# A change to a kernel

A Trainium2 kernel in raw Bass. Each change is traced through the code before it is run; then its result is given, and at the end why.

## The inputs

From the reference program:

~~~python
D_MODEL = 1024
BATCH = 1
SEQ = 512
DEPTH = 2
N_META = 16
BLOCK_Q = 128
MIX_WIDTH = D_MODEL // 2
V_HEAD_DIM = 64
MLA_HEADS = MIX_WIDTH // V_HEAD_DIM
QK_NOPE_DIM = 64
QK_ROPE_DIM = 32
QK_HEAD_DIM = QK_NOPE_DIM + QK_ROPE_DIM
Q_LORA_RANK = 3 * D_MODEL // 8
KV_LORA_RANK = D_MODEL // 4
ROPE_BASE = 10000.0
CONV_WIDTH = MIX_WIDTH
CONV_K = 3
S5_WIDTH = MIX_WIDTH
S5_GROUP = 16
S5_GROUPS = S5_WIDTH // S5_GROUP
S5_STATE = 64
N_BRANCH = 3
D_FF = 128 * ((8 * D_MODEL // 3 + 127) // 128)
ALPHA = (2.0 * DEPTH) ** 0.25
BETA = (8.0 * DEPTH) ** -0.25
LN_EPS = 1e-5
RMS_EPS = 1e-6
IN_SPLITS = (Q_LORA_RANK, KV_LORA_RANK, QK_ROPE_DIM, CONV_WIDTH, CONV_WIDTH, CONV_WIDTH, S5_WIDTH, N_BRANCH * D_MODEL)
D_IN = sum(IN_SPLITS)
kernel_name = "hybrid_mla_shortconv_s5_deepnorm_macaron"
~~~

The reference program's inputs, by name, type and shape:

~~~text
x: float32 [1, 512, 1024]
meta: float32 [16, 1024]
ffn1_w_gate: float32 [2, 1024, 2816]
ffn1_w_up: float32 [2, 1024, 2816]
ffn1_w_down: float32 [2, 2816, 1024]
ln1_g: float32 [2, 1024]
ln1_b: float32 [2, 1024]
w_in: float32 [2, 1024, 5792]
mla_q_norm_g: float32 [2, 384]
mla_w_uq: float32 [2, 384, 768]
mla_kv_norm_g: float32 [2, 256]
mla_w_ukv: float32 [2, 256, 1024]
mla_w_o: float32 [2, 512, 1024]
conv_w: float32 [2, 3, 512]
conv_b: float32 [2, 512]
conv_w_out: float32 [2, 512, 1024]
s5_a_re: float32 [2, 32, 64]
s5_a_im: float32 [2, 32, 64]
s5_log_dt: float32 [2, 32]
s5_b_re: float32 [2, 32, 64, 16]
s5_b_im: float32 [2, 32, 64, 16]
s5_c_re: float32 [2, 32, 16, 64]
s5_c_im: float32 [2, 32, 16, 64]
s5_d: float32 [2, 32, 16]
s5_w_glu: float32 [2, 512, 512]
s5_b_glu: float32 [2, 512]
s5_w_out: float32 [2, 512, 1024]
w_o: float32 [2, 1024, 1024]
ln2_g: float32 [2, 1024]
ln2_b: float32 [2, 1024]
ffn2_w_gate: float32 [2, 1024, 2816]
ffn2_w_up: float32 [2, 1024, 2816]
ffn2_w_down: float32 [2, 2816, 1024]
ln3_g: float32 [2, 1024]
ln3_b: float32 [2, 1024]
~~~

## The kernel

This version passes the check below. Parts that the changes do not touch are left out, as marked.

~~~python
import numpy as np
import concourse.bass as bass
from concourse import mybir
from contextlib import ExitStack
P = 128
D_MODEL, SEQ, DEPTH, N_META = 1024, 512, 2, 16
L = SEQ + N_META
HALF = L // 2
TB = 3
TOK = HALF // TB
SUM_AT = 272
MIX = D_MODEL // 2
HEADS, NOPE, ROPE, VDIM = 8, 64, 32, 64
# ... lines 14 to 20 left out
KD, NF, MT = D_MODEL // P, D_FF // P, MIX // P
TC = 8
# ... lines 23 to 25 left out
QT = [(i * P, min(P, L - i * P)) for i in range((L + P - 1) // P)]
NQ = len(QT)
# ... lines 28 to 36 left out
SLOTS = 4
RAW = 2
STATES_AT = 8
AHEAD = SLOTS - 1
PARTS = [(0, 6), (6, 8), (14, 8)]
PART_AT = [sum(2 * nf + KD for _, nf in PARTS[:n]) for n in range(len(PARTS))]
FFN_CH = 2 * NF + len(PARTS) * KD
WHOLE = KD // 2
# ... lines 45 to 50 stand in the diff
B_CONV = B_M1 + N_M1
B_V = B_CONV + 3 * MT
B_GLU = B_V + 2
B_HEAD = B_GLU + MT
B_MERGE = B_HEAD + 4 * HEADS
B_WO = B_MERGE + 4 * KD
B_FFN2 = B_WO + KD
CH = B_FFN2 + FFN_CH
# ... lines 59 to 80 left out
        self.eng, self.sem, self.base, self.per_layer = eng, sem, layer * per_layer, per_layer
# ... lines 82 to 99 left out
def build(nc, t):
# ... lines 101 to 104 left out
    with ctx:
        UNIT = L * 4
        base = (nc.sbuf_base + 31) // 32 * 32
        ctx.enter_context(nc.sbuf_tensor("arena", [P, ARENA_WORDS], f32))
# ... lines 109 to 118 left out
        xh, _ = new("x_hi", [P, KD, L], f32r)
# ... lines 120 to 126 left out
        U = lambda k: m0 + k * UNIT
        stat, stat_off = new("stat", [P, 5, L])
        ident, _ = new("ident", [P, P])
        ones, _ = new("ones", [P, P])
# ... lines 131 to 143 left out
        tok_tmp, _ = new("token_tmp", [P, 2, TB])
# ... lines 145 to 174 left out
        yh = at("s5_y_hi", [P, MT, L], f32r, U(41))
        yl = at("s5_y_lo", [P, MT, L], f32r, U(45))
# ... lines 177 to 182 left out
        slf = at("s5_rest", [P, MT, L], f32, U(28))
        ol = at("att_lo", [P, MT, L], f32r, U(32))
        olf = at("att_rest", [P, MT, L], f32, U(32))
        V = at("v", [P, NQ, HEADS * VDIM], f32, U(36))
        PT = at("probs_T", [P, NQ, L], f32, U(41))
# ... lines 188 to 190 left out
        vb = at("v_head", [P, 2, NQ, VDIM], f32, stat_off + 3 * UNIT)
# ... lines 192 to 196 left out
        ps = ctx.enter_context(nc.psum_tensor("ps", [P, 8, 512], f32))
        pair = lambda k: ps[:, 2 * k:2 * k + 2, 0:HALF]
        two = lambda ap: ap.rearrange("p (h t) -> p h t", h=2)
        HALVES = [slice(0, HALF), slice(HALF, L)]
        def sem(name):
            return ctx.enter_context(nc.semaphore(name))
        w_loaded = [sem(f"w_loaded{s}") for s in range(RAW)]
        w_rounded, w_split, chunk_done = sem("w_rounded"), sem("w_split"), sem("chunk_done")
        const_in, out_written = sem("const_in"), sem("out_written")
        x_ready = [sem("x_ready_a"), sem("x_ready_b")]
# ... lines 207 to 213 stand in the diff
        z_taken, ln_sums, ln_stat = sem("z_taken"), sem("ln_sums"), sem("ln_stat")
        ln_square = sem("ln_square")
# ... lines 216 to 226 left out
            sem("lat_ready"))
        k_zero, k_ready, k_taken, y_ready, y_taken, gelu_done, yh_done, y_split = (
# ... lines 229 to 235 stand in the diff
        s_split, o_split = sem("s_split"), sem("o_split")
        s_done, nb_ready, p_exp, p_ready, t_done, pt_done, pv_done, o_done = (
            sem("s_done"), sem("nb_ready"), sem("p_exp"), sem("p_ready"), sem("t_done"), sem("pt_done"),
# ... lines 239 to 245 stand in the diff
            eng.sem_inc(passed, 1)
        def loop(eng, start, end):
            eng.sem_inc(passed, 1)
            return eng.Fori(start, end)
        def takes_at(l, which, part):
            return l * TAKES + (0, FFN_TAKES, FFN_TAKES + WHOLE)[which] + part * KD
        def done_at(l, c):
            return l * CH + (c + 1 + SLOTS)
        @block.sync
        def _(sp):
            def load(l, c, it_chunks, ncols, src, k):
                wait_apart(sp, w_split, l * CH + it_chunks + (c + 1))
                dst = w_raw[:, c % RAW, 0:ncols].rearrange("p (k m) -> p k m", k=k)
                sp.dma_start(dst, src).then_inc(w_loaded[c % RAW], 16)
            def rows(w, l, r0, nk, c0, nm):
                return w[ds(l, 1), r0:r0 + nk * P, ds(c0, nm)].rearrange("a (k p) m -> p (a k) m", p=P)
            def load_q(l, c, it_chunks, h):
                wait_apart(sp, w_split, l * CH + it_chunks + (c + 1))
                dst = w_raw[:, c % RAW, 0:3 * P].rearrange("p (k m) -> p k m", k=3)
                uq, rot = t["mla_w_uq"], ROPE // 2
                sp.dma_start(dst[:, :, 0:QKD], rows(uq, l, 0, 3, h * QKD, QKD)).then_inc(w_loaded[c % RAW], 16)
# ... lines 267 to 269 left out
            def load_kr(l, c):
                wait_apart(sp, w_split, l * CH + (c + 1))
                dst = w_raw[:, c % RAW, 0:8 * P].rearrange("p (k m) -> p k m", k=KD)
                w_in, rot, at_ = t["w_in"], ROPE // 2, KR_AT + ROPE
                sp.dma_start(dst[:, :, 0:at_], rows(w_in, l, 0, KD, C_KR - KR_AT, at_)).then_inc(w_loaded[c % RAW], 16)
# ... lines 275 to 277 left out
            def ffn(l, b0, wg, wu, wd):
                for (f0, nf), at_ in zip(PARTS, PART_AT):
                    bu, bd = b0 + at_, b0 + at_ + 2 * nf
                    with sp.Fori(0, nf // 2) as i:
                        for j in range(2):
                            for n, w in enumerate((wg, wu)):
                                load(l, bu + 2 * j + n, i * 4, 8 * P, rows(w, l, 0, KD, (i * 2 + (f0 + j)) * P, P), KD)
# ... lines 285 to 291 stand in the diff
                for n, c0 in enumerate([C_U + P * k for k in range(MT)] + [P * k for k in range(5)]):
                    load(l, B_M1 + n, 0, 8 * P, rows(w_in, l, 0, KD, c0, P), KD)
# ... lines 294 to 297 left out
                w_v = t["mla_w_ukv"].rearrange("l r (h s d) -> l r h s d", h=HEADS, s=2)
# ... lines 299 to 323 left out
            for h, t0 in enumerate((N_META, HALF)):
                t1 = (h + 1) * HALF
                for k in range(KD):
                    sp.wait_ge(ln_out[h], (DEPTH - 1 if h == 0 else 3 * DEPTH - 1) * KD + k + 1)
                    sp.dma_start(t["out"][k * P:(k + 1) * P, t0 - N_META:t1 - N_META], z[:, k, t0:t1]).then_inc(out_written, 16)
            sp.wait_ge(out_written, 32 * KD)
        @block.gpsimd
        def _(pool):
# ... lines 332 to 357 left out
            pool.sem_inc(w_split, RAW)
# ... lines 359 to 375 left out
        def _(pe):
            pe.sem_inc(chunk_done, SLOTS)
            pe.sem_inc(t_done, 2)
# ... lines 379 to 382 left out
            def product(out, c, k0, hi, lo, n_tiles, first, last, m=P, at=0, split=None, halves=(0, 1), behind_first=None):
                s = c % SLOTS
                for n, (w, x) in enumerate(((w_hi, hi), (w_hi, lo), (w_lo, hi))):
# ... lines 386 to 389 left out
                    for k in range(n_tiles):
                        cols = slice((at + k) * m, (at + k + 1) * m)
                        for h in halves:
                            ins = nc.tensor.matmul(out[0:m, h], w[:, s, cols], x[:, k0 + k, HALVES[h]],
                                                   start=first and k == 0 and n == 0,
                                                   stop=last and k == n_tiles - 1 and n == 2)
                return ins
            def by_tiles(l, outs, c, hi, lo, ready, n0, nk=KD, halves=(0, 1), free=(), at_tile=None, then=None):
                for k in range(nk):
                    if k == at_tile:
                        then()
# ... lines 401 to 407 stand in the diff
                        for n, (w, x) in enumerate(((w_hi, hi), (w_hi, lo), (w_lo, hi))):
                            if k == 0 and n == 2:
                                split_ready(l, c + j)
                            for h in halves:
                                ins = nc.tensor.matmul(out[:, h], w[:, (c + j) % SLOTS, k * P:(k + 1) * P],
                                                       x[:, k, HALVES[h]],
                                                       start=k == 0 and n == 0, stop=k == nk - 1 and n == 2)
                        if k == nk - 1 and 1 in halves:
                            ins.then_inc(chunk_done, 1)
            def first_products(l, c, x0, n):
                by_tiles(l, [pair(0), pair(1)], c, xh, xl, x_ready[0], x0, halves=(0,),
                         free=[(z_half[1], n * 4 + (7 + j)) for j in range(2)], at_tile=KD - 2,
# ... lines 420 to 427 left out
                for j in (2, 3):
                    product(pair(j), c + j, 0, xh, xl, KD, True, True, halves=(1,)).then_inc(chunk_done, 1)
# ... lines 430 to 433 left out
            def layer_norm_first(l, which):
                n = l * 3 + which
                pe.wait_ge(ln_sums, n * 3 + 2)
                sum_over_features(stat[:, 1], pair(2)).then_inc(ln_stat, 1)
# ... lines 438 to 458 left out
            def last_tiles(l, which, c, hi, lo, nk):
                n = l * 3 + which
                t0 = takes_at(l, which, (len(PARTS) - 1) * (which != 1))
                for h in range(2):
                    for d in range(WHOLE, KD):
# ... lines 464 to 479 left out
                        ins.then_inc(half_done if h == 0 else chunk_done, 1)
# ... lines 481 to 484 left out
            def ffn(l, b0, w):
                x0 = l * 24 + w * 16
                for part, ((f0, nf), at_) in enumerate(zip(PARTS, PART_AT)):
                    bu, bd = b0 + at_, b0 + at_ + 2 * nf
                    n0 = (l * 2 + w) * NF + f0
                    t0 = takes_at(l, 2 * w, part)
                    if part == 0:
                        pe.wait_ge(silu_done, n0 + 2)
                        pe.wait_ge(hid_done, n0 + 2)
# ... lines 494 to 496 left out
                    with loop(pe, 1 if part == 0 else 0, nf // 2) as i:
                        for j in range(2):
                            c = bu + 2 * j
                            rounded(l, c, i * 4)
                            pe.wait_ge(silu_done, n0 + i * 2 + (j + 1))
                            product(pair(2 * j), c, 0, xh, xl, KD, True, True, split=(l, c, i * 4)).then_inc(chunk_done, 1)
                            rounded(l, c + 1, i * 4)
                            pe.wait_ge(z_taken, t0 + 2)
                            pe.wait_ge(hid_done, n0 + i * 2 + (j + 1))
                            product(pair(2 * j + 1), c + 1, 0, xh, xl, KD, True, True, split=(l, c + 1, i * 4)).then_inc(chunk_done, 1)
                    pe.wait_ge(silu_done, n0 + (nf + 1))
                    def down(d, at_loop, hid):
                        c = bd + d
                        pe.wait_ge(z_taken, t0 + at_loop + (d + 1))
                        if hid:
                            split_ready(l, c, at_loop)
                            pe.wait_ge(hid_done, n0 + (nf + 1))
# ... lines 514 to 516 left out
                        else:
                            rounded(l, c, at_loop)
                            product(pair(d % 2), c, 0, gh, gl, nf, True, True, split=(l, c, at_loop)).then_inc(chunk_done, 1)
# ... lines 520 to 527 left out
                    else:
                        pe.wait_ge(silu_done, n0 + (nf + 2))
# ... lines 530 to 544 left out
            def m1(l):
                pe.wait_ge(m1_taken, l * (N_M1 - 1) + SLOTS)
                first_products(l, B_M1, l * 24 + 8, l * 3)
                for n in range(SLOTS, N_M1):
# ... lines 549 to 555 left out
                    product(pair(n % 4), c, 0, xh, xl, KD, True, True, split=(l, c)).then_inc(chunk_done, 1)
# ... lines 557 to 569 left out
            def latent_sums(l):
                for n in range(2):
                    pe.wait_ge(rms_sums, l * 2 + (n + 1))
                    pe.wait_ge(f_taken, l * MT + (3 + n))
                    sum_over_features(stat[:, 3 + n], pair(2 + n)).then_inc(rms_stat, 1)
            def conv(l):
                for n in range(3 * MT):
# ... lines 577 to 588 left out
                    product(pair(CONV_PAIR[n]), c, 0, xh, xl, KD, True, True, split=(l, c)).then_inc(chunk_done, 1)
# ... lines 590 to 602 left out
            def s5_outputs(l):
# ... lines 604 to 606 left out
                for m in range(MT):
# ... lines 608 to 610 left out
                    for j in range(TC):
                        for bank, (lo, up) in enumerate(((0, 4), (4, 8))):
# ... lines 613 to 615 left out
                            nc.tensor.matmul(ps[:, a + bank, (s0 - lo) * NC:4 * NC], K[:, m, j, :],
                                             ug[:, s0 - j:up - j, m, :], start=j == 0, stop=False,
                                             skip_group_check=True)
                    for s in range(TC):
                        for ri in range(2):
                            for q in range(4):
                                p = 4 * m + q
                                ins = nc.tensor.matmul(
                                    ps[32 * q:32 * q + 32, a + s // 4, (s % 4) * NC:(s % 4 + 1) * NC],
                                    cl[:, s, ri, p * 32:(p + 1) * 32], X[:, ri, p, :],
# ... lines 626 to 633 stand in the diff
                pe.wait_ge(conv_taken, l * 3 * MT + 3 * MT)
                for k in range(2):
                    c = B_V + k
                    s = c % SLOTS
                    split_ready(l, c)
# ... lines 639 to 647 stand in the diff
                    split_ready(l, c, i * 8)
                    pe.wait_ge(conv_sig, l * HEADS + i * 2 + b)
                    product(pair(3 - b), c, 0, cqh, cql, 3, True, True).then_inc(chunk_done, 1)
                def make_k(i, b):
                    c = B_HEAD + 4 * b + 1
                    split_ready(l, c, i * 8)
                    pe.wait_ge(conv_mul, l * HEADS + i * 2 + b)
                    product(pair(2 + b), c, 0, kvh3, kvl3, 2, True, True).then_inc(chunk_done, 1)
# ... lines 656 to 660 left out
                def branch(i, b, part):
                    c = B_HEAD + 4 * b + 3
                    if part == 0:
                        split_ready(l, c, i * 8)
                        pe.wait_ge(o_done, l * HEADS + i * 2 + b)
                    return product(pair(3 - b), c, 2 * part, zh, zl, 2, part == 0, part == 1, at=2 * part)
                def scores(h0, b, j):
                    q0, nq = QT[j]
                    if j == 0:
                        pe.wait_ge(q_ready, h0 + (b + 1))
                        pe.wait_ge(k_copied, h0 + (b + 1))
                    if j < NQ - 1:
                        ins = nc.tensor.matmul(ps[:, j % 2, 0:q0 + P], qT[0:QKD, b, q0:q0 + nq],
                                               kT[0:QKD, b, 0:q0 + P], start=True, stop=True)
                    else:
                        for h in range(2):
                            ins = nc.tensor.matmul(ps[0:nq, h, 0:HALF], qT[0:QKD, b, q0:q0 + nq],
                                                   kT[0:QKD, b, h * HALF:(h + 1) * HALF], start=True, stop=True)
                    ins.then_inc(s_done, 1)
                def transposes(h0, b, j):
                    q0, nq = QT[j]
                    buf = (NQ * b + j) % 2
                    wait_apart(pe, p_ready, (h0 + b) * NQ + (j + 1))
                    wait_apart(pe, pt_done, (h0 + b) * NQ + (j + 1))
                    for k in range(j + 1):
                        k0, nk = QT[k]
                        if nk == P:
                            ins = nc.tensor.transpose(ps[:, 2 + buf, k * nq:(k + 1) * nq],
                                                      pr[0:nq, buf, k0:k0 + P], ident[0:nq, 0:nq])
                        else:
                            ins = nc.tensor.matmul(ps[0:nk, 2 + buf, k * nq:(k + 1) * nq],
# ... lines 692 to 715 stand in the diff
                    transposes(h0, b, 0)
                    scores(h0, b, 2)
                    transposes(h0, b, 1)
                    scores(h0, b, 3)
                    gate(i, b, 1).then_inc(chunk_done, 1)
                    transposes(h0, b, 2)
                    branch(i, b, 0)
# ... lines 723 to 740 stand in the diff
                with loop(pe, 0, HEADS // 2 - 1) as i:
                    head(i, 0, i)
                    head(i, 1, i + 1)
# ... lines 744 to 751 stand in the diff
                            n = 2 * b + r
# ... lines 753 to 758 stand in the diff
                            if b == 0:
                                pe.wait_ge((s_split, o_split)[r], l * MT + MT)
                            product(pair(2 * (n % 2) + 1), c + 1, 0, yhi, ylo, MT, True, True, split=(l, c + 1, i * 8)).then_inc(chunk_done, 1)
            def w_o(l):
                pe.wait_ge(merge_mul, l * 2 * KD + (2 * KD + 1))
                by_tiles(l, [pair(0), pair(1)], B_WO, mh, ml, mix_done, l * KD)
                layer_norm_first(l, 1)
                for d in range(2, WHOLE):
                    c = B_WO + d
                    rounded(l, c)
                    pe.wait_ge(z_taken, takes_at(l, 1, 0) + (d + 1))
# ... lines 770 to 775 stand in the diff
                conv(l)
                s5_outputs(l)
# ... lines 778 to 787 left out
        def _(act):
            def ACTV(out, in_, f=ACT.Copy, **kw):
                return nc.scalar.activation(out, in_, f, **kw)
            def round_ahead(l, c, per4=0, i=None, times=1):
                c += AHEAD
                if isinstance(i, int):
                    c, i = c + i * per4 * SLOTS, None
                n = max(COLS[c % CH], COLS[(c + (times - 1) * per4 * SLOTS) % CH])
                v, free = l * (CH // RAW) + (c // RAW + 1), l * CH + (c + 1)
                if i is not None:
                    v, free = v + i * (per4 * SLOTS // RAW), free + i * (per4 * SLOTS)
                act.wait_ge(chunk_done, free)
                act.wait_ge(w_loaded[c % RAW], v * 16)
                ACTV(w_hi[:, c % SLOTS, 0:n], w_raw[:, c % RAW, 0:n]).then_inc(w_rounded, 1)
# ... lines 802 to 814 left out
            def norm_tile(l, which, k, h):
# ... lines 816 to 822 left out
                ACTV(z[:, k, HALVES[1]], z[:, k, HALVES[1]], ACT.Identity, bias=par[:, col:col + 1]).then_inc(ln_out[1], 1)
                act.wait_ge(ln_out[1], n * KD + (k + 1))
                ACTV(xh[:, k, HALVES[1]], z[:, k, HALVES[1]]).then_inc(ln_hi, 1)
# ... lines 826 to 852 left out
            def ffn(l, b0, w):
                def gate(part, i, j, ahead=True):
# ... lines 855 to 858 left out
                    if isinstance(i, int):
                        act.wait_ge(chunk_done, done_at(l, c + 4 * i))
                        dst = glf[:, 2 * i + j]
                    else:
                        act.wait_ge(chunk_done, done_at(l, c) + i * 4)
                        dst = glf[:, ds(i * 2 + j, 1)].rearrange("p a t -> p (a t)")
                    ACTV(two(dst), pair(2 * j), ACT.Silu).then_inc(silu_done, 1)
                    round_ahead(l, c + 1, 1, i, nf // 2)
                gate(0, 0, 0, ahead=False)
                if w == 0:
                    act.wait_ge(s5p_in, l * 16 + 16)
                    ACTV(s5p[:, 2], s5p[:, 2], ACT.Exp).then_inc(dt_done, 1)
                gate(0, 0, 1)
                if w == 0:
# ... lines 873 to 875 left out
                    ACTV(s5p[:, 7], s5p[:, 4], ACT.Sin, scale=0.5).then_inc(trig_done, 1)
# ... lines 877 to 892 left out
            def take_turned(l, n):
                act.wait_ge(lf_turned, l * 8 + (n + 1))
                ACTV(lfT[:, n % 2, 4 * (n // 2):4 * (n // 2) + 4],
                     ps[:, 4 + n % 4, :].rearrange("p (q n) -> p q n", q=4)).then_inc(lf_taken, 1)
            def take_toeplitz(l):
                wait_apart(act, k_zero, l + 1)
                for m in range(MT):
                    act.wait_ge(k_ready, l * MT + (m + 1))
                    for q in range(4):
                        r = slice(32 * q, 32 * q + 32)
                        ACTV(K[r, m, :, r], ps[r, 2 + m, 0:TC * 32].rearrange("p (j o) -> p j o", j=TC)).then_inc(k_taken, 1)
            act.sem_inc(silu_done, 2)
# ... lines 905 to 916 stand in the diff
                act.wait_ge(x_ready[1], l * 24 + 8)
                act.dma_start(par[:], t["par"][ds(l, 1)].rearrange("a p c -> (a p) c")).then_inc(par_in, 16)
# ... lines 919 to 922 left out
                for n in range(N_M1):
# ... lines 924 to 936 left out
                    act.wait_ge(chunk_done, done_at(l, c))
# ... lines 938 to 943 left out
                    elif n < MT + 3:
                        ACTV(two(cqf[:, n - MT]), src).then_inc(m1_taken, 1)
                    else:
                        ACTV(two(kvf[:, n - MT - 3]), src).then_inc(m1_taken, 1)
                act.wait_ge(rms_taken, l + 1)
                ACTV(stat[:, 3:5], stat[:, 3:5], ACT.Sqrt).then_inc(rms_sd, 1)
# ... lines 950 to 953 left out
                for m in range(MT):
                    act.wait_ge(y_taken, l * MT + (m + 1))
                    ACTV(ug[:, :, m], ug[:, :, m], ACT.Gelu_apprx_tanh).then_inc(gelu_done, 1)
                act.wait_ge(kr_done, l + 1)
                for b in range(2):
                    ins = ACTV(kT[64:96, b], kr[64:96])
# ... lines 960 to 978 stand in the diff
                    ACTV(two(qT[0:NOPE, b]), pair(3 - b)[0:NOPE]).then_inc(q_copied, 1)
                def take_k(i, b):
                    c = B_HEAD + 4 * b + 1
                    act.wait_ge(chunk_done, done_at(l, c) + i * 8)
                    ACTV(two(kT[0:NOPE, b]), pair(2 + b)[0:NOPE]).then_inc(k_copied, 1)
                def take_v(i, b):
                    ACTV(vb[:, b], V[:, :, ds((i * 2 + b) * VDIM, VDIM)]).then_inc(vb_done, 1)
                def take_gate(i, b):
                    act.wait_ge(chunk_done, done_at(l, B_HEAD + 4 * b + 2) + i * 8)
                    act.wait_ge(conv_mul, l * HEADS + i * 2 + b)
                    ACTV(two(stat[:, 0]), pair(2 + b), ACT.Tanh, scale=0.5).then_inc(conv_sig, 1)
                def exps(i, b, j):
                    n, buf = (l * HEADS + i * 2 + b) * NQ + (j + 1), (NQ * b + j) % 2
                    q0, nq = QT[j]
# ... lines 993 to 999 left out
                def copy_t(i, b, j):
                    n, bank = (l * HEADS + i * 2 + b) * NQ + (j + 3), 2 + (NQ * b + j) % 2
                    q0, nq = QT[j]
# ... lines 1003 to 1009 left out
                    ins.then_inc(pt_done, 1)
                def take_o(i, b):
                    wait_apart(act, pv_done, l * HEADS + i * 2 + (b + 1))
                    ACTV(olf[64 * b:64 * b + 64, ds(i, 1)].rearrange("p a (h t) -> p (a h) t", h=2),
                         pair(2 + b)[64 * b:64 * b + 64]).then_inc(o_done, 1)
                def head(i, b, i_next, swapped=None):
# ... lines 1016 to 1031 left out
                    if i_next is not None:
                        take_k(i_next, 1 - b)
                        take_v(i_next, 1 - b)
                        round_ahead(l, B_HEAD + 4 * (1 - b), 2, i_next)
                        if swapped is not None:
                            act.wait_ge(w_swapped, swapped)
                        round_ahead(l, B_HEAD + 4 * (1 - b) + 1, 2, i_next)
                    take_o(i, b)
                round_ahead(l, B_HEAD)
                take_q(0, 0)
# ... lines 1042 to 1047 stand in the diff
                    head(i, 0, i, l * SWAPPED + (i * 2 + 4) * 32)
                    head(i, 1, i + 1, l * SWAPPED + (i * 2 + 5) * 32)
                head(HEADS // 2 - 1, 0, HEADS // 2 - 1)
                head(HEADS // 2 - 1, 1, None)
                with act.Fori(0, KD // 2) as i:
                    for n in range(4):
                        c = B_MERGE + 2 * n
                        round_ahead(l, c, 2, i, KD // 2)
                        act.wait_ge(chunk_done, done_at(l, c) + i * 8)
                        act.wait_ge(merge_mul, l * 2 * KD + i * 4 + (n + 1))
                        ACTV(two(stat[:, n % 2]), pair(2 * (n % 2)), ACT.Tanh, scale=0.5).then_inc(gate_sig, 1)
# ... lines 1059 to 1062 left out
        def _(dve):
            tt, ts, stt = nc.vector.tensor_tensor, nc.vector.tensor_scalar, nc.vector.scalar_tensor_tensor
# ... lines 1065 to 1071 left out
            def layer_norm(l, which, st, scale, bd):
                n = l * 3 + which
                t0 = takes_at(l, which, (len(PARTS) - 1) * (which != 1))
                def take(k):
                    dve.wait_ge(chunk_done, done_at(l, bd + k))
# ... lines 1077 to 1083 left out
                def take_half(k, h):
                    if h == 0:
                        dve.wait_ge(half_done, n * 4 + (k - 3))
                    else:
                        dve.wait_ge(chunk_done, done_at(l, bd + k))
# ... lines 1089 to 1122 left out
                def tail(h):
# ... lines 1124 to 1133 left out
                    ts(v_, v_, LN_EPS / ALPHA ** 2, None, ADD).then_inc(ln_var, 1)
# ... lines 1135 to 1166 left out
            def layer_norm_shift():
                tt(stat[:, 1], z[:, 0], z[:, 1], ADD).then_inc(ln_sums, 1)
            def ffn(l, b0, w, st):
                for part, ((f0, nf), at_) in enumerate(zip(PARTS, PART_AT)):
                    bu, bd = b0 + at_, b0 + at_ + 2 * nf
                    t0 = takes_at(l, 2 * w, part)
                    for f in range(nf):
                        n0 = (l * 2 + w) * NF + f0 + f
                        dve.wait_ge(silu_done, n0 + 3)
                        dve.wait_ge(chunk_done, done_at(l, bu + 2 * f + 1))
# ... lines 1177 to 1181 left out
                        if w == 1 and part == 0:
                            for k in ((f,), (f, f + 2))[f >= 4]:
                                tt(z[:, k, HALVES[0]], xhf[:, k, HALVES[0]], xlf[:, k, HALVES[0]], ADD)
                        if part == len(PARTS) - 1 and f == nf - 2:
                            layer_norm_shift()
                    if part == len(PARTS) - 1:
                        break
                    for d in range(KD):
                        dve.wait_ge(chunk_done, done_at(l, bd + d))
                        ins = stt(two(z[:, d]), pair(d % 2), 0.5 / ALPHA, two(z[:, d]), MUL, ADD)
# ... lines 1192 to 1197 stand in the diff
                    (s5_angles, s5_turn, s5_coefficients)[f](l, st)
                if part == 0 and f >= 3:
                    in_step(l, f - 3, st)
                if part == 1:
                    if f < 5:
# ... lines 1203 to 1215 stand in the diff
                dve.wait_ge(dt_done, l + 1)
                tt(q(3), q(2), q(0), MUL)
                st.done(tt(q(4), q(2), q(1), MUL))
                st.done(ts(q(5), q(4), TWO_PI_INV, ROUND, MUL, ADD))
                st.done(ts(q(5), q(5), ROUND, None, SUB))
                for c in (PI_A, PI_B, PI_C):
                    st.done(stt(q(4), q(5), -c, q(4), MUL, ADD))
                ts(q(4), q(4), SIN_MAX, -SIN_MAX, ALU.min, ALU.max).then_inc(trig_in, 1)
# ... lines 1224 to 1276 left out
            def in_step(l, j, st):
# ... lines 1278 to 1284 left out
                if j == TC - 1:
                    dve.sem_inc(lf_ready, 1)
# ... lines 1287 to 1299 left out
                     wi[:, :, 1:1 + w], w)
            def out_step(l, j, st):
# ... lines 1302 to 1308 stand in the diff
                p4 = [tmp[:, k] for k in range(4)]
                for dst, a, b in zip(p4, (lr, li, lr, li), (br, bi, bi, br)):
                    ins = tt(by_pair(dst), a, b, MUL)
                st.done(ins)
                tt(cl[:, j, 0], p4[0], p4[1], ADD)
                st.done(tt(cl[:, j, 1], p4[2], p4[3], SUB))
                if j == TC - 1:
                    dve.sem_inc(cl_ready, 1)
            def conv_tile(l, m, st):
                n0 = 3 * m
                def there(n):
                    dve.wait_ge(chunk_done, done_at(l, B_CONV + n0 + n))
# ... lines 1321 to 1370 left out
            def latent_sums(l, st):
# ... lines 1372 to 1382 left out
                dve.wait_ge(chunk_done, done_at(l, B_M1 + N_M1 - 1))
# ... lines 1384 to 1386 left out
                tt(kr[64:96], kr[64:96], stat[64:96, 2], ADD).then_inc(kr_done, 1)
            def latent_stats(l):
                dve.wait_ge(rms_stat, l * 2 + 2)
                for n, width in enumerate((QR, KVR)):
                    ins = ts(two(stat[:, 3 + n]), pair(2 + n), 1.0 / width, RMS_EPS, MUL, ADD)
                ins.then_inc(rms_taken, 1)
# ... lines 1393 to 1406 left out
            def s5_outputs(l, st):
                for m in range(MT):
                    dve.wait_ge(y_ready, l * MT + (m + 1))
                    half = lambda ap: ap.rearrange("p (h s) c -> p h s c", h=2)
                    stt(half(ug[:, :, m]), half(ug[:, :, m]), par[:, PC_D + m:PC_D + m + 1],
                        ps[:, 2 * (m % 2):2 * (m % 2) + 2, 0:HALF].rearrange("p h (s c) -> p h s c", s=TC // 2),
                        MUL, ADD).then_inc(y_taken, 1)
                tok = lambda ap: ap.rearrange("p (c s) -> p c s", s=TC)
                for m in range(MT):
                    dve.wait_ge(gelu_done, l * MT + (m + 1))
                    gelu = ug[:, :, m].rearrange("p s c -> p c s")
                    st.done(ts(tok(yh[:, m]), gelu, 1.0, None, MUL))
                    tt(tok(yl[:, m]), gelu, tok(yhf[:, m]), SUB).then_inc(y_split, 1)
# ... lines 1420 to 1426 stand in the diff
                def rope_q(i, b):
                    dve.wait_ge(chunk_done, done_at(l, B_HEAD + 4 * b) + i * 8)
                    src = pair(3 - b)
                    tt(two(qT[64:96, b]), src[64:96], two(rope_cos[64:96]), MUL)
                    follow(tt(two(stat[64:96, 1 + b]), src[96:128], two(rope_sin[96:128]), MUL),
                           q_turned, at_head(i, b) + 1)
                    tt(qT[64:96, b], qT[64:96, b], stat[64:96, 1 + b], ADD).then_inc(q_ready, 1)
                def row_max(i, b, j):
                    q0, nq = QT[j]
                    col = NQ * b + j
                    dve.wait_ge(s_done, at_head(i, b) * NQ + (j + 1))
# ... lines 1438 to 1445 left out
                def normalise(i, b, j):
                    q0, nq = QT[j]
                    col, buf = NQ * b + j, (NQ * b + j) % 2
                    dve.wait_ge(p_exp, at_head(i, b) * NQ + (j + 1))
# ... lines 1450 to 1453 left out
                def take_branch(i, b):
                    dve.wait_ge(conv_sig, at_head(i, b) + 1)
                    dve.wait_ge(chunk_done, done_at(l, B_HEAD + 4 * b + 3) + i * 8)
                    dst = mlf[:, ds(i * 2 + b, 1)].rearrange("p a (h t) -> p (a h) t", h=2)
                    stt(dst, two(stat[:, 0]), 1.0, pair(3 - b), ADD, MUL).then_inc(conv_mul, 1)
                def head(i, b, i_next, last=False):
# ... lines 1460 to 1467 left out
                    row_max(i, b, 4)
                    take_branch(i, b)
# ... lines 1470 to 1475 stand in the diff
                    head(i, 0, i)
                    head(i, 1, i + 1)
                    st.leave(HEADS // 2 - 1)
                head(HEADS // 2 - 1, 0, HEADS // 2 - 1)
                head(HEADS // 2 - 1, 1, 0, last=True)
            def split_branches(l, st):
                for m in range(MT):
                    st.done(ts(sh[:, m], slf[:, m], 1.0, None, MUL))
                    tt(sl[:, m], slf[:, m], shf[:, m], SUB).then_inc(s_split, 1)
                dve.wait_ge(o_done, l * HEADS + HEADS)
# ... lines 1486 to 1488 left out
            def merge(l, st):
                with loop(dve, 0, KD // 2) as i:
                    st.enter(i, 6)
                    for b in range(2):
                        k = ds(i * 2 + b, 1)
                        flat = lambda ap: ap[:, k].rearrange("p a t -> p (a t)")
                        for r in range(2):
                            n = 2 * b + r
                            dve.wait_ge(gate_sig, l * 2 * KD + i * 4 + (n + 3))
                            dve.wait_ge(chunk_done, done_at(l, B_MERGE + 2 * n + 1) + i * 8)
# ... lines 1499 to 1505 left out
            dve.sem_inc(hid_done, 2)
            dve.sem_inc(z_taken, 2)
            dve.sem_inc(z_half[1], 4)
            dve.sem_inc(merge_mul, 2)
            dve.memset(minus_half[:], -0.5)
            for v in (tok_mean, tok_root):
# ... lines 1512 to 1522 stand in the diff
                st = Steps(dve, dve_step, l, DVE_STEPS)
# ... lines 1524 to 1531 stand in the diff
                conv_tile(l, 0, st)
                scan_turned_back(l, 2, st)
# ... lines 1534 to 1551 left out
def _layout(inp):
    a = {n: np.ascontiguousarray(inp[n]) for n in _WEIGHTS}
    a["x_T"] = np.ascontiguousarray(np.concatenate([inp["meta"], inp["x"][0]], 0).T)
    tiles = lambda v: v.reshape(DEPTH, -1, P).transpose(0, 2, 1)
# ... lines 1556 to 1598 left out
~~~

## The check

Each version is built for the chip and then run in the instruction-level simulator with its race detector on. The run must end, and the outputs must be finite and agree with the reference within bounds. A version can fail by a data race, a semaphore race, a deadlock, NaN or inf, wrong values, a read of memory that it has not written, or a refusal by the build. The simulator fills memory that was never written with NaN and refuses most reads of bytes that still belong to an earlier tile.

## Change 1, to the kernel above

~~~diff
--- before.py
+++ after.py
@@ -45,6 +45,8 @@
 FFN_TAKES = (len(PARTS) - 1) * KD + WHOLE
 TAKES = 2 * FFN_TAKES + WHOLE
 HALF_BANK = [(0, 2, 1, 3), (0, 2, 0, 2)]
+V_BANK = [6, 7, 4, 5, 0]
+WARM = 30
 B_FFN1 = 0
 B_M1 = B_FFN1 + FFN_CH
 N_M1 = 10
@@ -207,7 +209,8 @@
         z_half = [sem("z_half_a"), sem("z_half_b")]
         half_done, ln_dev, ln_root = sem("half_done"), sem("ln_dev"), sem("ln_root")
         ln_out = [sem("ln_out_a"), sem("ln_out_b")]
-        tile_in = [sem(f"tile_in{k}") for k in range(KD)]
+        pair_in = [sem(f"pair_in{k}") for k in range(KD // 2)]
+        rest_in = [sem(f"rest_in{k}") for k in range(2)]
         par_in, s5p_in, b_in, c_in = sem("par_in"), sem("s5p_in"), sem("b_in"), sem("c_in")
         dve_step, passed = sem("dve_step"), sem("passed")
         silu_done, hid_done = sem("silu_done"), sem("hid_done")
@@ -229,7 +232,7 @@
             sem("k_zero"), sem("k_ready"), sem("k_taken"), sem("y_ready"), sem("y_taken"), sem("gelu_done"),
             sem("yh_done"), sem("y_split"))
         glu_sig, glu_out = sem("glu_sig"), sem("glu_out")
-        kr_done, kr_set, v_taken = sem("kr_done"), sem("kr_set"), sem("v_taken")
+        kr_done, kr_set, v_done, v_taken = sem("kr_done"), sem("kr_set"), sem("v_done"), sem("v_taken")
         q_copied, k_copied, q_turned, q_ready, vb_done = (sem("q_copied"), sem("k_copied"), sem("q_turned"),
                                                           sem("q_ready"), sem("vb_done"))
         w_swapped, conv_sig, conv_mul = sem("w_swapped"), sem("conv_sig"), sem("conv_mul")
@@ -239,7 +242,7 @@
             sem("pv_done"), sem("o_done"))
         gate_sig, merge_mul, mix_rest, mix_hi_done, mix_done = (sem("gate_sig"), sem("merge_mul"), sem("mix_rest_done"),
                                                                 sem("mix_hi_done"), sem("mix_done"))
-        ones_set, first_hi = sem("ones_set"), sem("first_hi")
+        ones_set, first_hi, table_set = sem("ones_set"), sem("first_hi"), sem("table_set")
         block = ctx.enter_context(nc.Block())
         def wait_apart(eng, s, value):
             eng.wait_ge(s, value)
@@ -285,7 +288,6 @@
                     with sp.Fori(0, KD // 2) as i:
                         for d in range(2):
                             load(l, bd + d, i * 2, nf * P, rows(wd, l, f0 * P, nf, (i * 2 + d) * P, P), nf)
-            sp.dma_start(z[:, 0], t["x_T"][0:P, :]).then_inc(tile_in[0], 16)
             with sp.Fori(0, DEPTH) as l:
                 ffn(l, B_FFN1, t["ffn1_w_gate"], t["ffn1_w_up"], t["ffn1_w_down"])
                 w_in = t["w_in"]
@@ -401,7 +403,7 @@
                     for j, out in enumerate(outs):
                         if k == 0:
                             rounded(l, c + j)
-                            if j < len(free):
+                            if j < len(free) and free[j]:
                                 pe.wait_ge(*free[j])
                         if j == 0:
                             pe.wait_ge(ready, n0 + (k + 1))
@@ -626,8 +628,8 @@
                                     start=False, stop=ri == 1, skip_group_check=True)
                     ins.then_inc(y_ready, 1)
             def glu(l):
-                pe.wait_ge(v_taken, l * NQ + NQ)
-                by_tiles(l, [pair(m) for m in range(MT)], B_GLU, yh, yl, y_split, l * MT, nk=MT)
+                by_tiles(l, [pair(MT - 1 - m) for m in range(MT)], B_GLU, yh, yl, y_split, l * MT, nk=MT,
+                         free=[(v_taken, l * NQ + 2), (v_taken, l * NQ + 4), None, (v_taken, l * NQ + NQ)])
             def values(l):
                 pe.wait_ge(lat_ready, l * 5 + 5)
                 pe.wait_ge(y_taken, l * MT + MT - 1)
@@ -639,9 +641,14 @@
                     for i in range(NQ):
                         tok = slice(k * L + i * P, k * L + (i + 1) * P)
                         for n, (x, w) in enumerate(((kvh, w_hi), (kvl, w_hi), (kvh, w_lo))):
-                            ins = nc.tensor.matmul(ps[:, (4 + i) % 8, :], x[:, tok], w[:, s, 0:HEADS * VDIM],
+                            ins = nc.tensor.matmul(ps[:, V_BANK[i], :], x[:, tok], w[:, s, 0:HEADS * VDIM],
                                                    start=k == 0 and n == 0, stop=k == 1 and n == 2)
-                    ins.then_inc(chunk_done, 1)
+                        if k == 1:
+                            ins.then_inc(v_done, 1)
+                    if k == 0:
+                        ins.then_inc(chunk_done, 1)
+                pe.wait_ge(v_done, l * NQ + NQ)
+                pe.sem_inc(chunk_done, 1)
             def heads(l):
                 def make_q(i, b):
                     c = B_HEAD + 4 * b
@@ -692,24 +699,24 @@
                                                    pr[0:nq, buf, k0:k0 + nk], ident[0:nq, 0:nq],
                                                    start=True, stop=True)
                     ins.then_inc(t_done, 1)
-                def values_sum(h0, b, last):
-                    wait_apart(pe, pt_done, (h0 + b) * NQ + (NQ + 2))
+                def values_ready(h0, b, tiles, last):
+                    wait_apart(pe, pt_done, (h0 + b) * NQ + (tiles + 2))
                     wait_apart(pe, vb_done, h0 + (b + 1))
                     if last:
                         pe.wait_ge(conv_sig, h0 + (b + 1))
                     else:
                         pe.wait_ge(q_copied, h0 + (b + 2))
                         pe.wait_ge(q_turned, h0 + (b + 2))
-                    for half in range(2):
-                        todo = [k for k in range(NQ) if QT[k][0] < (half + 1) * HALF]
-                        for k in todo:
-                            k0, nk = QT[k]
-                            q0 = max(k0, half * HALF)
-                            ins = nc.tensor.matmul(
-                                ps[64 * b:64 * b + 64, 4 + 2 * b + half, q0 - half * HALF:HALF],
-                                vb[0:nk, b, k, :], PT[0:nk, k, q0:(half + 1) * HALF],
-                                start=k == 0, stop=k == todo[-1], skip_group_check=True)
-                    ins.then_inc(pv_done, 1)
+                def values_sum(h0, b, half):
+                    todo = [k for k in range(NQ) if QT[k][0] < (half + 1) * HALF]
+                    for k in todo:
+                        k0, nk = QT[k]
+                        q0 = max(k0, half * HALF)
+                        ins = nc.tensor.matmul(
+                            ps[64 * b:64 * b + 64, 4 + 2 * b + half, q0 - half * HALF:HALF],
+                            vb[0:nk, b, k, :], PT[0:nk, k, q0:(half + 1) * HALF],
+                            start=k == 0, stop=k == todo[-1], skip_group_check=True)
+                    return ins
                 def head(i, b, i_next, last=False):
                     h0, n0, n = l * HEADS + i * 2, l * HEADS + i_next * 2, 1 - b
                     gate(i, b, 0)
@@ -723,18 +730,27 @@
                     transposes(h0, b, 3)
                     scores(h0, b, 4)
                     branch(i, b, 1).then_inc(chunk_done, 1)
-                    if not last:
-                        make_q(i_next, n)
+                    if last:
+                        values_ready(h0, b, 3, last)
+                        values_sum(h0, b, 0)
+                        transposes(h0, b, 4)
+                        values_ready(h0, b, NQ, last)
+                        values_sum(h0, b, 1).then_inc(pv_done, 1)
+                        return
+                    make_q(i_next, n)
                     transposes(h0, b, 4)
-                    if not last:
-                        make_k(i_next, n)
-                    values_sum(h0, b, last)
-                    if not last:
-                        scores(n0, n, 0)
-                        scores(n0, n, 1)
+                    make_k(i_next, n)
+                    values_ready(h0, b, NQ, last)
+                    for half in range(2):
+                        ins = values_sum(h0, b, half)
+                    ins.then_inc(pv_done, 1)
+                    scores(n0, n, 0)
+                    scores(n0, n, 1)
+                pe.wait_ge(glu_sig, l * MT + 1)
+                make_q(0, 0)
+                pe.wait_ge(glu_sig, l * MT + 2)
+                make_k(0, 0)
                 pe.wait_ge(glu_sig, l * MT + MT)
-                make_q(0, 0)
-                make_k(0, 0)
                 pe.wait_ge(kr_set, l + 1)
                 scores(l * HEADS, 0, 0)
                 scores(l * HEADS, 0, 1)
@@ -744,8 +760,6 @@
                 head(HEADS // 2 - 1, 0, HEADS // 2 - 1)
                 head(HEADS // 2 - 1, 1, 0, last=True)
             def merge(l):
-                pe.wait_ge(o_done, l * HEADS + HEADS)
-                pe.wait_ge(conv_mul, l * HEADS + HEADS)
                 with loop(pe, 0, KD // 2) as i:
                     for b in range(2):
                         for r, (yhi, ylo) in enumerate(((sh, sl), (oh, ol))):
@@ -753,6 +767,9 @@
                             c = B_MERGE + 2 * n
                             rounded(l, c, i * 8)
                             pe.wait_ge(gate_sig, l * 2 * KD + i * 4 + (n + 1))
+                            if n == 1:
+                                pe.wait_ge(o_done, l * HEADS + HEADS)
+                                pe.wait_ge(conv_mul, l * HEADS + HEADS)
                             product(pair(2 * (n % 2)), c, 0, xh, xl, KD, True, True, split=(l, c, i * 8)).then_inc(chunk_done, 1)
                             rounded(l, c + 1, i * 8)
                             pe.wait_ge(merge_mul, l * 2 * KD + i * 4 + (n + 1))
@@ -770,6 +787,8 @@
                     product(pair(d % 2), c, 0, mh, ml, KD, True, True, split=(l, c)).then_inc(chunk_done, 1)
                 last_tiles(l, 1, B_WO, mh, ml, KD)
             pe.wait_ge(ones_set, 1)
+            for n in range(WARM):
+                nc.tensor.matmul(ps[:, 7, 0:P], ones[:], ones[:], start=True, stop=True)
             with loop(pe, 0, DEPTH) as l:
                 ffn(l, B_FFN1, 0)
                 m1(l)
@@ -905,12 +924,20 @@
             act.sem_inc(gate_sig, 2)
             act.sem_inc(m1_taken, 4)
             act.sem_inc(pt_done, 2)
-            for k in range(1, KD):
-                act.dma_start(z[:, k], t["x_T"][k * P:(k + 1) * P, :]).then_inc(tile_in[k], 16)
+            x_in = t["x_T"].rearrange("(k p) t -> p k t", p=P)
+            for k in range(0, KD, 2):
+                act.dma_start(z[:, k:k + 2, HALVES[0]], x_in[:, k:k + 2, HALVES[0]]).then_inc(pair_in[k // 2], 16)
+            for n in range(2):
+                k = slice(n * KD // 2, (n + 1) * KD // 2)
+                act.dma_start(z[:, k, HALVES[1]], x_in[:, k, HALVES[1]]).then_inc(rest_in[n], 16)
+            act.wait_ge(ones_set, 1)
+            ACTV(tok_tmp[:, 0, 0:1], ones[:, 0:1], ACT.Silu).then_inc(table_set, 1)
+            for c in range(2):
+                round_ahead(0, c - AHEAD)
             for dst, name in ((ident[:], "c_ident"), (mask[:], "c_mask"), (rope_cos[64:96, :], "c_cos"),
                               (rope_sin[64:96, :], "c_sin"), (rope_sin[96:128, :], "c_sin")):
                 act.dma_start(dst, t[name]).then_inc(const_in, 16)
-            for c in range(SLOTS):
+            for c in range(2, SLOTS):
                 round_ahead(0, c - AHEAD)
             with act.Fori(0, DEPTH) as l:
                 act.wait_ge(ln_out[0], l * KD)
@@ -960,19 +987,16 @@
                 ins.then_inc(kr_set, 1)
                 for k in range(2):
                     round_ahead(l, B_V + k)
-                act.wait_ge(chunk_done, done_at(l, B_V + 1))
                 for k in range(NQ):
-                    ACTV(V[:, k], ps[:, (4 + k) % 8, :]).then_inc(v_taken, 1)
+                    act.wait_ge(v_done, l * NQ + (k + 1))
+                    ACTV(V[:, k], ps[:, V_BANK[k], :]).then_inc(v_taken, 1)
                 for m in range(MT):
                     if m == MT - AHEAD:
                         act.wait_ge(w_swapped, l * SWAPPED + 64)
                     round_ahead(l, B_GLU + m)
                     act.wait_ge(chunk_done, done_at(l, B_GLU + m))
-                    if m >= 2:
-                        act.wait_ge(glu_out, l * MT + (m - 1))
-                    ACTV(two(stat[:, 2 + m % 2]), pair(m), ACT.Sigmoid,
+                    ACTV(two(stat[:, m]), pair(MT - 1 - m), ACT.Sigmoid,
                          bias=par[:, PC_GB + m:PC_GB + m + 1]).then_inc(glu_sig, 1)
-                wait_apart(act, glu_out, l * MT + MT)
                 def take_q(i, b):
                     c = B_HEAD + 4 * b
                     act.wait_ge(chunk_done, done_at(l, c) + i * 8)
@@ -1042,6 +1066,7 @@
                 act.wait_ge(w_swapped, l * SWAPPED + 3 * 32)
                 round_ahead(l, B_HEAD + 1)
                 take_k(0, 0)
+                wait_apart(act, glu_out, l * MT + MT)
                 wait_apart(act, v_taken, l * NQ + NQ)
                 take_v(0, 0)
                 with act.Fori(0, HEADS // 2 - 1) as i:
@@ -1192,6 +1217,8 @@
                         follow(ins, z_taken, t0 + (d + 3))
                         if w == 0 and part == 0 and d < 6:
                             turn_step(l, d, st)
+                        if w == 0 and part == 1 and d in (1, 3, 5):
+                            out_step(l, (d + 1) // 2, st)
                 layer_norm(l, 2 * w, st, 0.5 / ALPHA, b0 + PART_AT[-1] + 2 * PARTS[-1][1])
             def tables_beside(l, part, f, st):
                 if part == 0 and f < 3:
@@ -1203,13 +1230,12 @@
                         in_step(l, f + 3, st)
                     elif f == 5:
                         turn_step(l, 6, st)
+                    elif f == 6:
                         turn_step(l, 7, st)
                         cmul(st, [bS[:, 0], bS[:, 1]], each(s5cf[:, 0], 32), each(s5cf[:, 1], 32), by_pair(bS[:, 0]),
                              by_pair(bS[:, 1]), 32)
-                    else:
-                        out_step(l, f - 5, st)
-                if part == 2 and f < 5:
-                    out_step(l, f + 3, st)
+                if part == 2 and f < 4:
+                    out_step(l, f + 4, st)
             s5_q = lambda k: s5p[:, k]
             def s5_angles(l, st):
                 q = s5_q
@@ -1302,7 +1328,7 @@
                 if j == 1:
                     dve.wait_ge(c_in, l * 16 + 16)
                     st.done(ts(cl[:, 0, 1], cl[:, 0, 1], -1.0, None, MUL))
-                if j == 3:
+                if j == 4:
                     dve.wait_ge(lf_turned, l * 8 + 8)
                 lr, li = (s5lam[:, n].unsqueeze(2).to_broadcast([P, PAIRS, 32]) for n in range(2))
                 br, bi = (by_pair(cl[:, j - 1, n]) for n in range(2))
@@ -1420,7 +1446,7 @@
                 for m in range(MT):
                     dve.wait_ge(glu_sig, l * MT + (m + 1))
                     gelu = ug[:, :, m].rearrange("p s c -> p c s")
-                    tt(tok(slf[:, m]), gelu, tok(stat[:, 2 + m % 2]), MUL).then_inc(glu_out, 1)
+                    tt(tok(slf[:, m]), gelu, tok(stat[:, m]), MUL).then_inc(glu_out, 1)
             def heads(l, st):
                 scale = QKD ** -0.5
                 at_head = lambda i, b: l * HEADS + i * 2 + b
@@ -1470,6 +1496,7 @@
                     normalise(i, b, 4)
                     if not last:
                         rope_q(i_next, 1 - b)
+                dve.wait_ge(glu_out, l * MT + MT)
                 rope_q(0, 0)
                 with loop(dve, 0, HEADS // 2 - 1) as i:
                     st.enter(i, 30)
@@ -1512,11 +1539,15 @@
                 dve.memset(v[:], 0.0)
             dve.memset(stat[:, 1:3, HALVES[1]], 0.0).then_inc(ln_sums, 1)
             dve.memset(ones[:], 1.0).then_inc(ones_set, 1)
-            for k in range(KD):
-                dve.wait_ge(tile_in[k], 16)
-                ts(xh[:, k], z[:, k], 1.0, None, MUL).then_inc(first_hi, 1)
-                dve.wait_ge(first_hi, k + 1)
-                for h in range(2):
+            dve.wait_ge(table_set, 1)
+            for h in range(2):
+                for k in range(KD):
+                    if h == 0 and k % 2 == 0:
+                        dve.wait_ge(pair_in[k // 2], 16)
+                    if h == 1 and k % 4 == 0:
+                        dve.wait_ge(rest_in[k // 4], 16)
+                    ts(xh[:, k, HALVES[h]], z[:, k, HALVES[h]], 1.0, None, MUL).then_inc(first_hi, 1)
+                    dve.wait_ge(first_hi, h * KD + k + 1)
                     tt(xl[:, k, HALVES[h]], z[:, k, HALVES[h]], xhf[:, k, HALVES[h]], SUB).then_inc(x_ready[h], 1)
             dve.wait_ge(const_in, 16 * 5)
             with loop(dve, 0, DEPTH) as l:
@@ -1524,8 +1555,8 @@
                 ffn(l, B_FFN1, 0, st)
                 scan_begin(l, st)
                 latent_sums(l, st)
+                latent_stats(l)
                 scan(l, st)
-                latent_stats(l)
                 st.done(dve.memset(conv_u[:, 0:2], 0.0))
                 scan_turned_back(l, 0, st)
                 scan_turned_back(l, 1, st)
~~~

### Trace

1. Diff in order.
- New constants `V_BANK = [6, 7, 4, 5, 0]`, `WARM = 30`.
- Semaphores: eight `tile_in` become four `pair_in` plus two `rest_in`; `v_done` and `table_set` are added.
- SP loses its `z[:, 0]` load.
- `by_tiles` accepts a `None` in `free`.
- `glu` uses pairs 3, 2, 1, 0 with graded `v_taken` waits.
- `values` uses `V_BANK` and per-tile `v_done`.
- `values_sum` is split; the last head runs half 0 before transpose 4.
- Head entry and `merge` waits are graded.
- Thirty warm matmuls go to bank 7.
- ACT loads `x_T` by halves, does a dummy Silu, and rounds two chunks earlier.
- Sigmoids write `stat[:, m]`; `glu_out` waits move.
- `out_step` 1 to 3 move into part 1's down loop, and the `lf_turned` wait goes from j=3 to j=4.
- The first split runs half by half.
- `latent_stats` moves before `scan`.

2. Input load. `z[:, k:k + 2, HALVES[0]]` for k=0,2,4,6 covers eight tiles of columns 0..263. `rest_in` covers tiles 0-3 and 4-7 of 264..527. DVE waits on `pair_in[k // 2]` at even k and `rest_in[k // 4]` at k=0 and 4, each for 16 from one DMA. Every byte is awaited. `first_hi` reaches 8+k+1 in half 1, matching `h * KD + k + 1`. Each `x_ready[h]` still gets eight increments. Semaphore count: 8 removed, 6+2 added, net zero.

3. Start-up cycle? DVE posts `ones_set`, then waits for `table_set`. ACT issues DMAs, waits for `ones_set`, and posts `table_set` after a Silu that reads memset bytes. It writes only `tok_tmp[:, 0, 0:1]`, and DVE proceeds only after that. PE warm matmuls wait on `ones_set`; both operands are the 128x128 fp32 tile, and bank 7 columns 0..127 are only written. Rounding chunks 0 and 1 needs `chunk_done` (seeded with 4) and the SP loads (seeded by `pool.sem_inc(w_split, RAW)`). No cycle.

4. `values`. Banks 6, 7, 4, 5, 0 are the old set in another order. Its `y_taken` wait of MT-1 = 3 frees m=2's banks 0 and 1. For k=1, tile i's last matmul posts `v_done`; ACT copies bank 6 while PE writes bank 7, so there is no shared bank. The second chunk's increment is a `pe.sem_inc`; the Skill's PSUM page warns that sequencer increments do not follow completion. Here `pe.wait_ge(v_done, l * NQ + NQ)` stands in front, so all ten groups are complete. ACT's `round_ahead(l, B_GLU)` needs that increment, and nothing PE waits on in between comes from ACT. Closed.

5. `glu` banks. Pair 3 is banks 6,7, needing 2 takes; pair 2 is banks 4,5, needing 4; pair 0 includes bank 0, needing 5. These match `V_BANK`. Pair 1 has `None`: its last reader is the `y_taken` read of m=3. The `ready` wait on `y_split` at j=0, k=0 comes from a DVE instruction issued after that read, in a FIFO engine. Closed.

6. Sigmoid rows. `stat[:, m]` takes rows 0..3, one each, so the removed `glu_out` ring waits are not needed. Later overwriters: `vb` begins at row 3, and `take_v(0, 0)` now has `wait_apart(act, glu_out, l * MT + MT)` before it. Row 0 is written by `take_gate`, later on ACT. Row 1 is written by `rope_q(0, 0)`, behind DVE's new `glu_out` wait. `take_q` and `take_k` now run ahead of that wait and touch `qT`, `kT`. `kT` rows were already written before the GLU while `ug` was live; the address of `qT` is left out.

7. Head entry. `make_q(0, 0)` writes pair 3 after `glu_sig` 1, which read pair 3; `make_k` writes pair 2 after 2; scores use banks 0 and 1 after all four. Matches.

8. Last head. Half 0 covers queries below 264, hence key and query tiles 0,1,2. `values_ready(h0, b, 3, last)` asks for `pt_done` +5, which with the seed of 2 means tiles 0..2 copied. Does the earlier `conv_sig` wait deadlock? DVE's `take_branch` waits for the same `conv_sig` before `normalise(…, 4)`, on which transpose 4 already depended. No new cycle. Half 0 writes bank 6, whose gate was read under `conv_sig`; concurrent copies use banks 2,3 and PT columns from 384 on. Closed.

9. `merge`. n=0 writes banks 0,1: score tile 4's readers finish before `p_ready`, which transpose 4 awaited. Its second product writes banks 2,3, covered by the full `pt_done` wait. n=1 first touches pair 2, then pair 3, after `o_done` and `conv_mul`. ACT's tanh into `stat[:, 0]` lost its route through `conv_mul`; yet PE awaited the last `p_ready`, posted by DVE after `take_branch` in its order. Closed.

10. Table steps. Part 0 runs `in_step` 0..2 and turns 0..5; part 1 runs `in_step` 3..7, turn 6 at f=5, turn 7 at f=6; down d=1,3,5 gives `out_step` 1,2,3; part 2 f=0..3 gives 4..7. All seven occur once in order, so the `st` count per layer is unchanged. Is `out_step` 3 safe before `lf_turned`? That depends on whether `cl[:, 3]` shares bytes with what PE turns. The layout lines are left out; steps 1 and 2 already ran without the wait.

11. `latent_stats` before `scan`. It needs `rms_stat` from PE's `latent_sums`, which waits for `f_taken` of MT. If `scan` were the taker, DVE would wait on itself; if `scan_begin` or ACT is, it closes. The increment is in left-out lines. DVE's `scan_begin` and `latent_sums` still precede it, and nothing printed places the take in `scan`.

12. Weighing. The printed bank and row reuses close with exact counts, and the new last-head order adds no cycle. The riskiest new access is `out_step` 3 ahead of the `lf_turned` wait, then the `latent_stats` move; neither shows a fault in printed lines. The riskiest visible access, the sigmoids' four `stat` rows against `vb` and `rope_q`, closes with the two moved `glu_out` waits. The forecast is a pass, with doubt left on the unseen layout.

Verdict before the run: it passes the check (chance of passing: 70 in 100).

### Result

The version passed the check.

## Why change 1 passed

A near version failed with a data race:

~~~text
RaceCondition: Single-core race (core 0)
WRITE(stat_55) without proper synchronization with prior op READ(stat_55) which is DVE instruction #544, but this WRITE is only synchronized with DVE instructions through #542.
Prior Instruction I-13916 : DVE TensorTensor wait:S[glu_sig]>=R[DVE_tmp_13542] out=[dt.float32@s5_rest_106_set+528:[[2112, 128], [1, 528]]] in=[dt.float32@s5_u_83_set+66:[[2112, 128], [1, 66], [264, 8]], dt.float32@stat_55_set+528:[[2640, 128], [1, 528]]] op=AluOpType.mult  update:S[glu_out]++1
[cut]
~~~

From that version to this one:

~~~diff
--- before.py
+++ after.py
@@ -1497,4 +1497,5 @@
                     if not last:
                         rope_q(i_next, 1 - b)
+                dve.wait_ge(glu_out, l * MT + MT)
                 rope_q(0, 0)
                 with loop(dve, 0, HEADS // 2 - 1) as i:
~~~

The riskiest reuse is `stat` row 1. The sigmoids now write `stat[:, m]`, rows 0 to 3, and DVE reads row m in the product that increments `glu_out`. Later on DVE, `rope_q(0, 0)` writes `stat[64:96, 1 + b]`, which is row 1 for b=0. The added `dve.wait_ge(glu_out, l * MT + MT)` holds it until all four products have completed.

The near version differs only by lacking that line. Its message names the reader I-13916: output `s5_rest` +528 and input `stat` +528, so m=1 and row 1. The unsynchronised write is cut from the message; the row-1 write in `rope_q(0, 0)` is the likely one. The message states the deciding rule: a write must be synchronised with the prior read, here DVE #544 while the writer is covered only through #542. Both are then on DVE, so the checker does not take queue order as completion.

In the old kernel the products read `stat[:, 2 + m % 2]`, rows 2 and 3, so this row-1 write was disjoint from them. ACT's relocated `wait_apart(act, glu_out, l * MT + MT)` stands before `take_v(0, 0)`, which overwrites from row 3. Nothing that `rope_q(0, 0)` waits for depends on it, so it does not order the DVE write.

On a chip. No chip run of this version is shown, and a pass in the simulator leaves that open.

The trace in hindsight. The forecast was right. Step 6 decided it: it paired row 1 with `rope_q(0, 0)` and named the DVE wait.

Two statements are false. Step 4 says "all ten groups are complete": `start` is only at k=0 and `stop` only at k=1, so there are five accumulation groups, swept twice. Step 12 says "the two moved glu_out waits": one is moved, on ACT, and DVE's is new.

Steps 10 and 11 rested on left-out lines. The pass settles both doubts for the simulator: `out_step` 3 before the `lf_turned` wait, and `latent_stats` before `scan`. Step 12 ranked those two above the `stat` reuse that the near version shows to be the live risk.

To carry over. When a change moves temporaries to other rows of a shared buffer, list every later writer of the new rows, those on the reader's own engine included, and find the completion wait that orders each after the read.
